# A change to a kernel

A Trainium2 kernel in raw Bass. Each change is traced through the code before it is run; then its result is given, and at the end why.

## The inputs

From the reference program:

~~~python
D_MODEL = 1024
BATCH = 1
SEQ = 256
DEPTH = 2
CTX_LEN = 256
GRID_W = 64
MLA_HEADS = 4
QK_NOPE = 64
QK_ROPE = 32
V_DIM = 64
Q_LORA = 256
KV_LORA = 128
ATTN_W = MLA_HEADS * V_DIM
Q_BLOCK = 128
ROPE_BASE = 10000.0
AXIS_DIM = QK_ROPE // 2
AXIS_FREQS = AXIS_DIM // 2
CONV_W = 256
CONV_K = 31
FOURIER_W = 256
FOURIER_GROUPS = 4
FOURIER_GDIM = FOURIER_W // FOURIER_GROUPS
SGU_W = 256
SGU_GROUPS = 4
SGU_GDIM = SGU_W // SGU_GROUPS
CHUNK = 128
MIX_W = ATTN_W + CONV_W + FOURIER_W + SGU_W
Q_OFF = 0
KV_OFF = Q_OFF + Q_LORA
ROPE_OFF = KV_OFF + KV_LORA
CONV_OFF = ROPE_OFF + QK_ROPE
FOUR_OFF = CONV_OFF + 2 * CONV_W
SGU_OFF = FOUR_OFF + FOURIER_W
GATE_OFF = SGU_OFF + 2 * SGU_W
IN_DIM = GATE_OFF + MIX_W
RMS_EPS = 1e-6
LN_EPS = 1e-5
N_MIX_HEADS = 16
HEAD_DIM = D_MODEL // N_MIX_HEADS
N_HEADS_DIL = 6
DILATED_PAIRS = ((128, 1), (512, 4), (2048, 16))
N_HEADS_DIFF = 4
DIFF_QK_DIM = HEAD_DIM // 2
N_HEADS_SB = 6
D_IN = sum(IN_SIZES)
D_FF = 2816
NORM_EPS = 1e-6
def setup_inputs(seed=0):
    out = dict(first_inputs(seed))
    for name, value in second_inputs(seed + 1).items():
        if name != "x":
            out[name + "_2"] = value
    return out
def setup_inputs(seed=0):
    import zlib
    import numpy as np
    out = dict(_drawn_inputs(seed))
    spreads = {}
    factors = {'ctx': 4.5,
     'b_ada': 3.865,
     'norm_g': 5.325,
     'q_norm_g': 8.0,
     'kv_norm_g': 8.0,
     'conv_b': 8.0,
     'conv_ln_g': 8.0,
     'conv_ln_b': 35.131,
     'b_pw': 25.939,
     'b_fourier': 23.341,
     'sgu_ln_g': 8.0,
     'sgu_ln_b': 8.0,
     'diff_subln_gain_2': 14.577}
    for name, (base, spread) in spreads.items():
        noise = np.random.default_rng([zlib.crc32(name.encode()), seed]).standard_normal(out[name].shape)
        drawn = base * np.exp(spread * noise) if base else spread * noise
        out[name] = __import__('jax').numpy.asarray(drawn.astype(out[name].dtype))
    for name, factor in factors.items():
        out[name] = (out[name] * factor).astype(out[name].dtype)
    return out
~~~

## The kernel

This version passes the check below. Parts that the changes do not touch are left out, as marked.

~~~python
from contextlib import ExitStack
import numpy as np
import concourse.bass as bass
from concourse import mybir
F32 = mybir.dt.float32
F32R = mybir.dt.float32r
ACT = mybir.ActivationFunctionType
ALU = mybir.AluOpType
AXX = mybir.AxisListType.X
P = 128
D = 1024
KD = D // P
T = 256
TT = 512
RMS_EPS = 1e-6
# ... lines 16 to 24 left out
FG_DIM = 64
# ... lines 26 to 31 left out
N_DIL, N_DIFF, N_SB = 6, 4, 6
FF = 2816
FFN_PAIRS = FF // (2 * P)
FFN_CHUNKS = FF // P
FFN_SLOTS = 3 * FFN_PAIRS
# ... lines 37 to 44 stand in the diff
        self.nc, self.ctx, self.table = nc, ctx, table
        self.sems, self.counts = {}, {}
    def sem(self, stage):
        if stage not in self.sems:
            self.sems[stage] = self.ctx.enter_context(self.nc.semaphore(stage))
        return self.sems[stage]
    def done(self, stage, *key):
        s = self.sem(stage)
        self.counts[stage] = self.counts.get(stage, 0) + 1
        self.table[(stage,) + key] = self.counts[stage]
        return s, 1
    def at(self, stage, *key):
        return self.sem(stage), self.table.get((stage,) + key, 1)
def constants():
# ... lines 59 to 66 left out
    scale = 1.0 / np.sqrt(T * FG_DIM)
# ... lines 68 to 127 left out
PROJ2, PB2 = [], {}
for s, (_, kind, blocks) in enumerate(MIX_SLOTS):
# ... lines 130 to 133 left out
for _, kind, blocks, _ in PROJ2:
# ... lines 135 to 139 left out
def program(nc, I, out, table):
    ctx = ExitStack()
    with ctx:
        def sb(name, shape, scope=ctx, dt=F32):
            return scope.enter_context(nc.sbuf_tensor(name, shape, dt))
        M = Marks(nc, ctx, table)
        done, at = M.done, M.at
# ... lines 147 to 151 left out
        X = sb("residual", [P, 2, D])
# ... lines 153 to 157 left out
        stat = sb("stat", [P, 64])
        eps = sb("eps", [P, 4])
        gain_row = sb("gain_row", [P, D])
        ytmp = sb("scaled_out", [P, 2, 512])
        norm_row, norm_diag = ytmp[:, 0, 0:T], ytmp[:, 1, 0:T]
        lam_in = sb("lambda_in", [P, 2, 128])
        lamv = sb("lambda", [P, 2, 8])
        first = ctx.enter_context(ExitStack())
# ... lines 166 to 203 left out
        U = carve(1024).rearrange("p (j n) -> p j n", j=2)
# ... lines 205 to 213 left out
        XN2 = sb("x_scaled_2", [P, 2, D])
# ... lines 215 to 218 left out
        hbuf = sb("hidden", [P, 2, T])
        sgate = sb("silu_gate", [P, 2, T])
        gsum = sb("gate_sum", [P, 2, T])
# ... lines 222 to 231 left out
        unread = sgate[:, :, :].rearrange("p a b -> p (a b)")
# ... lines 233 to 242 left out
        B = [ctx.enter_context(nc.psum_tensor(f"bank{i}", [P, 512], F32)) for i in range(8)]
        slot_loaded = [M.sem(f"slot{i}_loaded") for i in range(RING)]
        s_silu, s_h, s_hh, s_hl = (M.sem(n) for n in ("silu_ready", "hidden_ready", "hidden_high_ready", "hidden_low_ready"))
        s_added, s_gate, s_up = M.sem("gate_parts_added"), M.sem("gate_sum_ready"), M.sem("up_sum_ready")
        s_high, s_low, s_used = (M.sem(n) for n in ("unit_high_ready", "unit_low_ready", "unit_used"))
# ... lines 248 to 258 left out
        def add(name, items):
# ... lines 260 to 282 left out
        SITES = [("ffn", 0), ("mix", 0), ("ffn", 1), ("ffn", 2), ("mix", 1), ("ffn", 3)]
        for kind, n in SITES:
# ... lines 285 to 291 left out
        UNITS2, unit_base = [], []
        for kind, n in SITES:
# ... lines 294 to 323 left out
        def step(v, j, per):
            return v if j is None else j * per + v
        def y_out(i, t, hf):
            return (s_used, unit_base[i + 1]) if (t, hf) == (1, 1) else at("y_ready", "site", i, t, hf)
        def unit_source(U):
            n, half, kind = UNITS2[U]
# ... lines 330 to 357 left out
        def _(sp):
# ... lines 359 to 376 left out
            def ffn(idx):
# ... lines 378 to 406 left out
        def _(pool):
# ... lines 408 to 486 left out
        def _(act):
# ... lines 488 to 527 left out
            def layer(L):
# ... lines 529 to 609 left out
                for j in range(2):
                    act.wait_ge(*at("conv_centred", L, j))
                    A(sq[:, j, 0:nq], cacc[:, j, 0:nq], ACT.Square).then_inc(*done("conv_square", L, j))
# ... lines 613 to 615 left out
                A(stat[:, 40:40 + nq // P], stat[:, 33:33 + 2 * (nq // P):2], ACT.Sqrt, bias=eps[:, 1:2]).then_inc(*done("v_root", L))
                act.wait_ge(*at("conv_var", L))
                act.wait_ge(*at("q_latent", L, 1))
                A(rq[:, 0, 0:nq], B[5][:, 0:nq], ACT.Sqrt, bias=eps[:, 1:2], scale=1.0 / 256).then_inc(*done("conv_root", L))
                gate_silu(3)
                gate_silu(4)
                for q in range(2):
                    act.wait_ge(*at("conv_normalised", L, q))
                    A(csg[:, q, 0:nq], cacc[:, q, 0:nq], ACT.Silu, scale=vT[:, L, R_CLG + q:R_CLG + q + 1], bias=vT[:, L, R_CLB + q:R_CLB + q + 1]).then_inc(*done("conv_act", L, q))
# ... lines 625 to 644 left out
                def weights(i):
                    seg, h, par = UNITS[i] + (i % 2,)
                    keys = TT if seg == 0 else T
                    for qt in range(2):
                        act.wait_ge(*at("neg_max", L, seg, h, qt))
                        A(Pm[par][:, qt, 0:keys], B[qt][:, 0:keys], ACT.Exp, bias=stat[:, 16 + 2 * par + qt:17 + 2 * par + qt], accum_out=stat[:, 20 + 2 * par + qt:21 + 2 * par + qt]).then_inc(*done("exp_ready", L, seg, h, qt))
# ... lines 651 to 656 left out
                UNITS = [(seg, h) for seg in range(nq // T) for h in range(HEADS)]
# ... lines 658 to 678 left out
            def high(U, j=None):
                act.wait_ge(*at_slot(UNITS2[U][0], j))
                if U >= SPLIT:
                    act.wait_ge(s_used, step(U - SPLIT + 1, j, 6))
                A(unit_in(WH, U), unit_source(U), ACT.Copy).then_inc(s_high, 1)
            layer(0)
            layer(1)
            A(stat[:, 60:61], eps[:, 0:1], ACT.Sqrt)
            act.wait_ge(*at("attn", 1, 0, 1))
            for unit in range(EARLY):
                high(unit)
            for t in range(2):
                for hf in range(2):
                    cut = slice(hf * 512, (hf + 1) * 512)
                    act.wait_ge(*x_half(1, t, hf))
                    A(XN2[:, t, cut], X[:, t, cut], ACT.Square, accum_out=stat[:, 2 * t + hf:2 * t + hf + 1]).then_inc(*done("final_squares", t, hf))
                    if hf == 0:
                        act.wait_ge(*at("final_squares", t, 0))
# ... lines 697 to 730 stand in the diff
                    if SITES[i][0] == "ffn":
                        act.wait_ge(*at("eps_scaled", i))
                    for hf in range(2):
                        act.wait_ge(*y_out(i, t, hf))
                        A(unread, B[4 + 2 * t + hf][:, :], ACT.Square, accum_out=stat[:, 32 + 2 * t + hf:33 + 2 * t + hf]).then_inc(*done("y_squares", i, t, hf))
                        if hf == 0:
                            act.wait_ge(*at("y_squares", i, t, 0))
                            A(stat[:, 36 + t:37 + t], stat[:, 32 + 2 * t:33 + 2 * t], ACT.Identity, bias=e, scale=by).then_inc(*done("y_squares", i, t, "scaled"))
                    act.wait_ge(*at("y_squares", i, t, 1))
                    A(stat[:, 38 + t:39 + t], stat[:, 33 + 2 * t:34 + 2 * t], ACT.Sqrt, bias=stat[:, 36 + t:37 + t], scale=by).then_inc(*done("y_root", i, t))
            def ffn(i, n):
                f0 = n * FFN_CHUNKS
                def silu(par, ready, free):
                    act.wait_ge(s_gate, ready)
                    if free is not None:
                        act.wait_ge(s_h, free)
                    A(sgate[:, par, :], gsum[:, par, :], ACT.Silu).then_inc(s_silu, 1)
                def hidden_high(par, ready, used, j=None):
                    act.wait_ge(s_h, ready)
                    if used is not None:
                        act.wait_ge(s_used, step(used + 1, j, 6))
                    A(HBH[:, par, :], hbuf[:, par, :], ACT.Copy).then_inc(s_hh, 1)
# ... lines 753 to 758 stand in the diff
                hidden_high(1, f0 + 2, None)
                high(a + 8)
                high(a + 9)
                high(a + 10)
                last_pair = a + 5 + 6 * (FFN_PAIRS - 2)
                def pair(a, f, j=None):
                    split = [U for U in range(a + 6, a + 12) if U < last_pair + 5]
                    for U in split[0:1]:
                        high(U, j)
                    silu(0, step(f + 1, j, 2), step(f - 1, j, 2))
                    hidden_high(0, step(f + 1, j, 2), a - 1, j)
                    for U in split[1:4]:
                        high(U, j)
                    silu(1, step(f + 2, j, 2), step(f, j, 2))
                    hidden_high(1, step(f + 2, j, 2), a + 2, j)
                    for U in split[4:]:
                        high(U, j)
# ... lines 776 to 791 left out
            def mix(i, n):
                u0 = unit_base[i]
                def projected(first, end):
                    for unit, kind, blocks, tiles in PROJ2[first:end]:
                        if 1 not in tiles:
                            continue
                        for q in range(len(blocks)):
                            high(u0 + unit + q + SPLIT)
# ... lines 800 to 809 left out
                def fractions(*heads):
# ... lines 811 to 813 left out
                    for h in heads:
                        act.wait_ge(*at("z_part", "abs", n, h))
                        A(ZE[:, h, :], ZE[:, h, :], ACT.Exp, scale=-1.0).then_inc(*done("z_part", "exp", n, h))
# ... lines 817 to 839 left out
                projected(18, 20)
                fractions(2, 3)
                projected(20, 22)
                act.wait_ge(*at("ob_sum", n))
                A(unread, B[4][:, :], ACT.Copy).then_inc(*done("ob_part", "copied", n))
                fractions(4, 5)
                for h in range(N_SB):
                    act.wait_ge(*at("z_part", "exp", n, h))
                    A(ZE[:, h, :], ZE[:, h, :], ACT.Ln, bias=1.0).then_inc(*done("z_part", "ln", n, h))
                projected(22, 24)
                act.wait_ge(*at("ob_part", "copied", n))
                A(unread, unread, ACT.Sqrt, bias=eps[:, 0:1]).then_inc(*done("ob_part", "root", n))
                for h in range(N_SB):
                    if h == 4:
                        high(u0 + 30)
                        high(u0 + 31)
# ... lines 856 to 862 stand in the diff
                if i == 1:
                    for m in range(2):
                        act.wait_ge(*at("lambda_part", "sums", m))
                        A(lamv[:, m, 2:4], lamv[:, m, 0:2], ACT.Exp).then_inc(*done("lambda_exp", m))
                (ffn if kind == "ffn" else mix)(i, n)
                site_tail(i)
        @block.vector
        def _(dve):
            TS, STT, TTn, CP = dve.tensor_scalar, dve.scalar_tensor_tensor, dve.tensor_tensor, dve.tensor_copy
            dve.wait_ge(*at("vec_transposed"))
            CP(vT[:, :, :], B[0][:, 0:384].rearrange("p (b n) -> p b n", b=3)).then_inc(*done("vec_T", 0))
            def scale_rows(site, tiles):
                for t in tiles:
                    dve.wait_ge(*at("rms_ready", *site, t))
                    dve.reciprocal(stat[:, 12 + t:13 + t], stat[:, 8 + t:9 + t]).then_inc(*done("inverse", "rms", *site, t))
                    dve.wait_ge(*at("inverse", "rms", *site, t))
                    if site == ("b1", 1):
                        dve.wait_ge(*at("y_ready", "b1", 0, 3 if t == 3 else 2, 1))
                    TS(XN(t), xt(t), stat[:, 12 + t:13 + t], None, ALU.mult).then_inc(*done("x_scaled", *site, t))
            def biased(m, b0, b1, stage):
                c = 64 * m + 2 * b0
                TTn(ada[:, m, b0:b1, :], B[7][:, c:c + 2 * (b1 - b0)].rearrange("p (b v) -> p b v", v=2), vT[:, m, b0:b1].unsqueeze(2).to_broadcast([P, b1 - b0, 2]), ALU.add).then_inc(*done(stage, m))
            def modulation(L):
# ... lines 886 to 893 left out
                STT(adag[:, :, :], ada[:, L, 8:16, :], 1.0, vT[:, L, R_NORM:R_NORM + 8].unsqueeze(2).to_broadcast([P, 8, 2]), ALU.add, ALU.mult).then_inc(*done("ada_ready", L))
            def split_low(u):
                dve.wait_ge(*at("first_high", "weight", u))
                TTn(first_low(u), first_raw(u), first_high(u).bitcast(F32), ALU.subtract).then_inc(*done("first_low", "weight", u))
            def branch_low(b):
                dve.wait_ge(*at("first_high", "branch", b))
                TTn(SGL[:, b, :], SG[:, b, :], SGH[:, b, :].bitcast(F32), ALU.subtract).then_inc(*done("first_low", "branch", b))
            def layer(L):
# ... lines 902 to 908 left out
                for c in range(1, KD, 2):
                    dve.wait_ge(*at("x_T", "b1", L, c))
                    TS(hT[:, c, 0:T], B[XB[L][c]][:, 0:T], adag[:, c, 0:1], ada[:, L, c, 0:1], ALU.mult, ALU.add)
                    TS(hT[:, c, T:TT], B[XB[L][c]][:, T:TT], adag[:, c, 1:2], ada[:, L, c, 1:2], ALU.mult, ALU.add).then_inc(*done("hT_ready_dve", "b1", L, c))
                    if L == 0 and c == 1:
                        split_low(1)
                    if L == 0:
                        for q in (c - 1, c):
                            dve.wait_ge(*at("first_high", "input", q))
                            dve.wait_ge(*at("hT_ready_act" if q % 2 == 0 else "hT_ready_dve", "b1", 0, q))
                            TTn(hL[:, q, :], hT[:, q, :], hH[:, q, :].bitcast(F32), ALU.subtract).then_inc(*done("first_low", "input", q))
# ... lines 920 to 936 left out
                TTn(krot[NOPE:QK, 0:T], B[6][NOPE:QK, 0:T], rcos, ALU.mult).then_inc(*done("key_rope", "cos", L))
                CP(krot[NOPE:QK, T:TT], B[6][NOPE:QK, T:TT]).then_inc(*done("key_rope", "copied", L))
                TTn(ropet[NOPE:QK, 0:T], B[7][NOPE:QK, 0:T], rsin, ALU.mult).then_inc(*done("key_rope", "sin", L))
                dve.wait_ge(*at("key_rope", "cos", L))
                dve.wait_ge(*at("key_rope", "sin", L))
                TTn(krot[NOPE:QK, 0:T], krot[NOPE:QK, 0:T], ropet[NOPE:QK, 0:T], ALU.add).then_inc(*done("key_rope", "ready", L))
# ... lines 943 to 1026 left out
                UNITS = [(seg, h) for seg in range(nq // T) for h in range(HEADS)]
                def row_max(i):
                    seg, h, par = UNITS[i] + (i % 2,)
                    for qt in range(2):
                        dve.wait_ge(*at("scores", L, seg, h, qt))
                        dve.reduce_max(stat[:, 16 + 2 * par + qt:17 + 2 * par + qt], B[qt][:, 0:TT if seg == 0 else T], AXX, negate=True).then_inc(*done("neg_max", L, seg, h, qt))
                def row_scale(i):
                    seg, h, par = UNITS[i] + (i % 2,)
# ... lines 1035 to 1037 left out
                    dve.reciprocal(stat[:, 24 + 2 * par:26 + 2 * par], stat[:, 20 + 2 * par:22 + 2 * par]).then_inc(*done("inverse", "p", L, seg, h))
                    dve.wait_ge(*at("inverse", "p", L, seg, h))
                    for qt in range(2):
                        TS(Pm[par][:, qt, 0:keys], Pm[par][:, qt, 0:keys], stat[:, 24 + 2 * par + qt:25 + 2 * par + qt], None, ALU.mult).then_inc(*done("p_ready", L, seg, h, qt))
                def gated_heads(p):
# ... lines 1043 to 1046 left out
                    TTn(sl, src, sl, ALU.mult).then_inc(*done("attn_ready", L, seg, j))
# ... lines 1048 to 1071 left out
                for t in range(nt):
                    for hf in range(2):
# ... lines 1074 to 1079 left out
                        TTn(ytmp[:, hf, :], B[YB[L][t, hf]][:, :], GB[:, t // 2, hf * 512:(hf + 1) * 512], ALU.mult).then_inc(*done("out_scaled", "b1", L, t, hf))
                        if (t, hf) in ADDED[L]:
                            x = xt(t)[:, hf * 512:(hf + 1) * 512]
                            dve.wait_ge(*at("out_scaled", "b1", L, t, hf))
                            TTn(x, x, ytmp[:, hf, :], ALU.add).then_inc(*done("x_added", L, t, hf))
# ... lines 1085 to 1088 left out
            def conv_steps(L):
                nseg = 2 if L == 0 else 1
                for k in range(CONV_K):
                    for j in range(2):
# ... lines 1093 to 1095 left out
                        if k == 0:
                            dve.wait_ge(*at("glu_ready", L, j))
                            TS(accv, src, w, vT[:, L, R_CB + j:R_CB + j + 1], ALU.mult, ALU.add).then_inc(*done("conv_tap", L, j, k))
                        else:
                            dve.wait_ge(*at("conv_tap", L, j, k - 1))
                            STT(accv, src, w, accv, ALU.mult, ALU.add).then_inc(*done("conv_tap", L, j, k))
                    yield
            def low(U, j=None):
                dve.wait_ge(s_high, step(U + 1, j, 6))
                TTn(unit_in(WL, U), unit_source(U), unit_in(WH, U).bitcast(F32), ALU.subtract).then_inc(s_low, 1)
            layer(0)
            layer(1)
            dve.wait_ge(M.sem("final_loaded"), 16)
            for t in range(2):
                dve.wait_ge(*at("final_root", t))
                dve.reciprocal(stat[:, 12 + t:13 + t], stat[:, 8 + t:9 + t]).then_inc(*done("inverse", "final", t))
                dve.wait_ge(*at("inverse", "final", t))
                for hf in range(2):
                    cut = slice(hf * 512, (hf + 1) * 512)
                    STT(X[:, t, cut], X[:, t, cut], stat[:, 12 + t:13 + t], gain_row[:, cut], ALU.mult, ALU.mult).then_inc(*done("final_scaled", t, hf))
            def lambdas():
                dve.wait_ge(M.sem("base_loaded"), 64)
                for m in range(2):
                    for q in range(2):
                        last = dve.tensor_tensor_reduce(out=S2[:, m, q * 32:q * 32 + 32], in0=lam_in[:, m, q * 64:q * 64 + 32], in1=lam_in[:, m, q * 64 + 32:q * 64 + 64], scale=1.0, scalar=0.0, op0=ALU.mult, op1=ALU.add, accum_out=lamv[:, m, q:q + 1])
                    last.then_inc(*done("lambda_part", "sums", m))
                for m in range(2):
                    init = LAM_INIT[m]
                    dve.wait_ge(*at("lambda_exp", m))
                    STT(lamv[:, m, 4:5], lamv[:, m, 3:4], init, lamv[:, m, 2:3], ALU.subtract, ALU.subtract).then_inc(*done("lambda_part", "ready", m))
                    TS(lamv[:, m, 5:6], vT[:, 2, R_SUB + m:R_SUB + m + 1], 1.0 - init, None, ALU.mult).then_inc(*done("lambda_part", "gain", m))
            def site_norm(i):
                for c in range(KD):
# ... lines 1129 to 1145 stand in the diff
                    dve.wait_ge(M.sem("gain_loaded"), 16 * (i + 1))
                    cut = slice(hf * 512, (hf + 1) * 512)
                    TTn(XN2[:, t, cut], B[4 + 2 * t + hf][:, :], gain_row[:, cut], ALU.mult).then_inc(*done("y_gained", i, t, hf))
                def update(t):
                    dve.wait_ge(*at("y_root", i, t))
# ... lines 1151 to 1153 left out
                    for hf in range(2):
                        cut = slice(hf * 512, (hf + 1) * 512)
                        dve.wait_ge(*at("y_gained", i, t, hf))
                        STT(X[:, t, cut], XN2[:, t, cut], sc, X[:, t, cut], ALU.mult, ALU.add).then_inc(*done("x_new", i, t, hf))
                for t in range(2):
                    gained(t, 0)
                    gained(t, 1)
# ... lines 1161 to 1185 stand in the diff
                low(a + 7)
                hidden_low(1, f0 + 2)
                low(a + 8)
                low(a + 9)
                low(a + 10)
# ... lines 1191 to 1207 stand in the diff
                with dve.Fori(0, FFN_PAIRS - 3) as j:
                    pair(a + 5, f0 + 2, j)
                pair(a + 5 + 6 * (FFN_PAIRS - 3), f0 + FFN_CHUNKS - 4)
                a, f = last_pair, f0 + FFN_CHUNKS - 2
                gate_sum(0, a + 1, f + 1)
# ... lines 1213 to 1221 stand in the diff
                hidden_low(1, f + 2)
                for U in ahead[2:]:
# ... lines 1224 to 1230 stand in the diff
                        src = B[PB2["v", b]][:, :].rearrange("p (t b n) -> p t b n", t=2, b=2)
                        dst = FV[:, :, :].rearrange("p t (b n) -> p t b n", n=P)[:, :, b:blocks[1] + 1:blocks[1] - b, :]
                        for t in range(2):
                            last = TS(dst[:, t], src[:, t], stat[:, 12 + t:13 + t], None, ALU.mult)
                        last.then_inc(*done("v2_ready", n, b))
# ... lines 1236 to 1248 stand in the diff
                    if u >= 2:
                        dve.wait_ge(*at("exp2_ready", n, u - 2))
                    for qt, (a, w) in enumerate(((0, P), (P, T))):
                        last = dve.tensor_tensor_reduce(out=S2[:, u % 2, a:a + w], in0=B[u % 2][:, a:a + w], in1=alibi[:, hd, a:a + w], scale=-1.0, scalar=-NEG, op0=ALU.add, op1=ALU.min, accum_out=stat[:, 16 + 2 * (u % 2) + qt:17 + 2 * (u % 2) + qt])
                    last.then_inc(*done("neg_max2", n, u))
                def unit_norm(u):
# ... lines 1255 to 1258 left out
                    if second:
                        TS(stat[:, 58:60], stat[:, 54 + 2 * (u % 2):56 + 2 * (u % 2)], lamv[:, n, 4:5], None, ALU.mult).then_inc(*done("lambda_part", "scaled", n, u))
                        dve.wait_ge(*at("lambda_part", "scaled", n, u))
                        dve.wait_ge(*at("p2_ready", n, u - 1))
                        for qt, (a, w) in enumerate(((0, P), (P, T))):
                            last = STT(SS[:, u % 4, a:a + w], SS[:, u % 4, a:a + w], stat[:, 58 + qt:59 + qt], SS[:, (u - 1) % 4, a:a + w], ALU.mult, ALU.add)
# ... lines 1265 to 1268 left out
                def split_out(b, src, stage):
                    CP(HH[:, b, :], src).then_inc(*done("o_part", n, "high", b))
                    dve.wait_ge(*at("o_part", n, "high", b))
                    TTn(HL[:, b, :], src, HH[:, b, :].bitcast(F32), ALU.subtract).then_inc(*done(stage, n, b))
# ... lines 1273 to 1280 left out
                def softplus(h):
                    dve.wait_ge(*at("z_part", "ln", n, h))
                    if h < 4:
                        STT(ZP[:, h, :], B[Z_BANK[h]][:, 0:384], 0.0, ZE[:, h, :], ALU.max, ALU.add).then_inc(*done("softplus_ready", n, h))
                    else:
                        dve.wait_ge(*at("z_positive", n, h))
                        TTn(ZP[:, h, :], ZP[:, h, :], ZE[:, h, :], ALU.add).then_inc(*done("softplus_ready", n, h))
                def log_weight(h):
                    dve.wait_ge(*at("z_less_sum", n, h))
                    STT(ZE[:, h, :], B[h % 4][:, 0:384], 0.0, gap, ALU.min, ALU.add).then_inc(*done("log_weight", n, h))
                def normed(b):
                    dve.wait_ge(*at("ob_part", "root", n))
                    dve.reciprocal(sgate[:, b, :], sgate[:, b, :]).then_inc(*done("ob_inverse", n, b))
                    dve.wait_ge(*at("ob_inverse", n, b))
                    dve.wait_ge(*at("lambda_part", "gain", n))
                    STT(OB2[:, b, :], OB2[:, b, :], lamv[:, n, 5:6], sgate[:, b, :], ALU.mult, ALU.mult).then_inc(*done("o_part", n, "normed", b))
                    dve.wait_ge(*at("o_part", n, "normed", b))
                    split_out(3 + b, OB2[:, b, :], "o_ready")
                def kept(b):
                    dve.wait_ge(*at("ob_ready", n, b))
                    dve.wait_ge(s_used, u0 + 24)
                    split_out(b, OB[:, b, :], "o_ready")
# ... lines 1303 to 1340 stand in the diff
                log_weight(0)
                log_weight(1)
                softplus(4)
                softplus(5)
# ... lines 1345 to 1347 left out
                low(u0 + 28)
                low(u0 + 29)
                normed(0)
                log_weight(4)
                log_weight(5)
                normed(1)
                stick(0)
                low(u0 + 30)
# ... lines 1356 to 1362 stand in the diff
                if i == 1:
                    lambdas()
                (ffn if kind == "ffn" else mix)(i, n)
                site_tail(i)
        @block.tensor
        def _(pe):
            mm, tr = pe.matmul, pe.transpose
            readers = {b: [] for b in range(8)}
            def hand_over(b, *reads):
                old, readers[b] = readers[b], list(reads)
                return old
# ... lines 1374 to 1415 left out
            def layer(L):
# ... lines 1417 to 1682 left out
                UNITS = [(seg, h) for seg in range(nq // T) for h in range(HEADS)]
# ... lines 1684 to 1782 left out
            def site_norm(i):
                def warm(count):
                    for _ in range(count):
                        mm(B[0][:, :], ident, KB[:, 0:512], start=True, stop=True)
                def turned(t, chunks):
                    for c in chunks:
                        half = c // 6
                        if t == 0 and half == 0:
                            for r in hand_over(X_BANK[c], ("input_ready", i, c if c < 4 else c + 2)):
                                pe.wait_ge(*at(*r))
                        pe.wait_ge(*(at("x_new", i - 1, t, c // 4) if i else at("final_scaled", t, c // 4)))
                        last = tr(B[X_BANK[c]][:, half * T + t * P:half * T + (t + 1) * P], X[:, t, c * P:(c + 1) * P], ident)
                        if t and (c < 4 or half):
                            last.then_inc(*done("x_T", "site", i, c if c < 4 else c - 2))
                for r in hand_over(0):
                    pe.wait_ge(*at(*r))
                warm(1 if i else WARM)
                turned(0, (0, 1, 2, 3))
                warm(1)
                turned(0, (4, 5, 6, 7))
                turned(1, (0, 1, 2, 3, 4, 6, 5, 7))
# ... lines 1804 to 1813 left out
            def feature_major(o, U, site=None):
                for k in range(KD):
                    if site is not None:
                        input_part(site, k)
                    last = three(o, lambda x: unit_in(W[x], U)[:, k, :], lambda y: H[y][:, k, :], k == 0, k == KD - 1)
                return last
# ... lines 1820 to 1826 left out
            def ffn(i, n):
                f0 = n * FFN_CHUNKS
                def gate_up(par, U, free, j=None, site=None):
                    if free is not None:
                        pe.wait_ge(s_h, free)
                    for q in range(2):
                        pe.wait_ge(s_low, step(U + q + 1, j, 6))
                        wide_product(B[2 * par + q], U + q, site if q == 0 else None).then_inc(s_used, 1)
                def down_row(par, U, t, first, final):
                    for hf in range(2):
                        last = three(B[4 + 2 * t + hf][:, :], lambda x: HB[x][:, par, t * P:(t + 1) * P], lambda y: W[y][:, U % SPLIT, hf * 512:(hf + 1) * 512], first, final)
                        if final and (t, hf) != (1, 1):
                            last.then_inc(*done("y_ready", "site", i, t, hf))
                    return last
                def down(par, U, ready, first, j=None):
                    pe.wait_ge(s_hl, ready)
                    pe.wait_ge(s_low, step(U + 1, j, 6))
                    for t in range(2):
                        last = down_row(par, U, t, first, False)
                    last.then_inc(s_used, 1)
                a = unit_base[i]
                for r in hand_over(0) + hand_over(1):
                    pe.wait_ge(*at(*r))
                gate_up(0, a, f0 if n else None, None, i)
                norm_sum(i)
                for r in hand_over(2) + hand_over(3):
                    pe.wait_ge(*at(*r))
# ... lines 1854 to 1860 stand in the diff
                    gate_up(0, a, step(f - 1, j, 2), j)
                    down(1, a + 2, step(f, j, 2), False, j)
                    gate_up(1, a + 3, step(f, j, 2), j)
                    down(0, a + 5, step(f + 1, j, 2), False, j)
                with pe.Fori(0, FFN_PAIRS - 3) as j:
                    pair(a + 5, f0 + 2, j)
# ... lines 1867 to 1873 stand in the diff
                        pe.wait_ge(s_hl, f + 1 + par)
                        pe.wait_ge(s_low, a + 6 + par)
                        last = down_row(par, a + 5 + par, t, False, par == 1)
                        if t:
                            last.then_inc(s_used, 1)
            def mix(i, n):
                u0 = unit_base[i]
                def product(unit, kind, blocks, tiles):
                    U, b = u0 + unit, blocks[0]
                    if kind == "qk":
                        for r in hand_over(PB2[kind, b], ("qk_ready", n, b)):
                            pe.wait_ge(*at(*r))
                        pe.wait_ge(s_low, U + 1)
                        feature_major(B[PB2[kind, b]][:, 0:T], U, i if unit == 0 else None).then_inc(s_used, 1)
                    else:
                        if 0 in tiles:
                            for r in hand_over(PB2[kind, b], ("v2_ready", n, b)):
                                pe.wait_ge(*at(*r))
                        pe.wait_ge(s_low, U + 2)
                        wide = [w[:, U % SPLIT:U % SPLIT + 2, :].rearrange("p u (k n) -> p k u n", k=8) for w in W]
                        for t in tiles:
                            o = B[PB2[kind, b]][:, t * T:(t + 1) * T].rearrange("p (u n) -> p u n", u=2)
                            for k in range(KD):
                                last = three(o, lambda x: H[x][:, k, t * P:(t + 1) * P], lambda y: wide[y][:, k], k == 0, k == KD - 1)
                        if 1 in tiles:
                            last.then_inc(s_used, 2)
# ... lines 1900 to 1978 left out
                def out_rows(k, tiles=(0, 1)):
                    U = u0 + 24 + k
                    pe.wait_ge(s_low, U + 1)
                    pe.wait_ge(*at("o_ready", n, k))
                    for t in tiles:
                        for hf in range(2):
                            last = three(B[4 + 2 * t + hf][:, :], lambda x: H[x][:, k, t * P:(t + 1) * P], lambda y: W[y][:, U % SPLIT, hf * 512:(hf + 1) * 512], k == 0, k == KD - 1)
                            if k == KD - 1 and (t, hf) != (1, 1):
                                last.then_inc(*done("y_ready", "site", i, t, hf))
                    if 1 in tiles:
                        last.then_inc(s_used, 1)
# ... lines 1990 to 2026 left out
                for b in range(2):
                    last = mm(B[4][:, b * T:(b + 1) * T], heads2, sgate[:, b, :], start=True, stop=True)
                last.then_inc(*done("ob_sum", n))
                z((4, 5), Z_BANK[4:6], SEEN)
                products(22, 24)
# ... lines 2032 to 2038 stand in the diff
                out_rows(1)
                z((4, 5), (0, 1), AGAIN)
                less_sums(4, 5)
                out_rows(2)
# ... lines 2043 to 2053 left out
            for i, (kind, n) in enumerate(SITES):
# ... lines 2055 to 2089 left out
~~~

## The check

Each version is built for the chip and then run in the instruction-level simulator with its race detector on. The run must end, and the outputs must be finite and agree with the reference within bounds. A version can fail by a data race, a semaphore race, a deadlock, NaN or inf, wrong values, a read of memory that it has not written, or a refusal by the build. The simulator fills memory that was never written with NaN and refuses most reads of bytes that still belong to an earlier tile.

## Change 1, to the kernel above

~~~diff
--- before.py
+++ after.py
@@ -37,8 +37,8 @@
 NEG = -1.0e30
 RING = 3
 SPLIT = 6
-EARLY = 3
-WARM = 12
+EARLY = 4
+WARM = 6
 X_BANK = (4, 5, 2, 3, 6, 7, 6, 7)
 class Marks:
     def __init__(self, nc, ctx, table):
@@ -697,34 +697,29 @@
                         A(stat[:, 28 + t:29 + t], stat[:, 2 * t:2 * t + 1], ACT.Identity, bias=eps[:, 0:1], scale=1.0 / D).then_inc(*done("final_squares", t, "scaled"))
                 act.wait_ge(*at("final_squares", t, 1))
                 A(stat[:, 8 + t:9 + t], stat[:, 2 * t + 1:2 * t + 2], ACT.Sqrt, bias=stat[:, 28 + t:29 + t], scale=1.0 / D).then_inc(*done("final_root", t))
-            def x_mean(i, t):
+            def x_square(i, t, hf):
+                act.wait_ge(*(at("x_new", i - 1, t, hf) if i else at("final_scaled", t, hf)))
+                A(XN2[:, t, hf * 512:(hf + 1) * 512], X[:, t, hf * 512:(hf + 1) * 512], ACT.Square, accum_out=stat[:, 2 * t + hf:2 * t + hf + 1]).then_inc(*done("sum_squares", "site", i, t, hf))
+            def site_norm(i):
                 for hf in range(2):
-                    act.wait_ge(*(at("x_new", i - 1, t, hf) if i else at("final_scaled", t, hf)))
-                    A(unread, X[:, t, hf * 512:(hf + 1) * 512], ACT.Square, accum_out=stat[:, 2 * t + hf:2 * t + hf + 1]).then_inc(*done("sum_squares", "site", i, t, hf))
-                    act.wait_ge(*at("sum_squares", "site", i, t, hf))
-                    if hf == 0:
-                        A(stat[:, 4 + t:5 + t], stat[:, 2 * t:2 * t + 1], ACT.Identity, bias=eps[:, 0:1], scale=1.0 / D).then_inc(*done("sum_squares", "site", i, t, "scaled"))
-                act.wait_ge(*at("sum_squares", "site", i, t, "scaled"))
-                A(stat[:, 6 + t:7 + t], stat[:, 2 * t + 1:2 * t + 2], ACT.Identity, bias=stat[:, 4 + t:5 + t], scale=1.0 / D).then_inc(*done("x_mean", i, t))
-            def site_norm(i):
-                x_mean(i, 0)
+                    x_square(i, 0, hf)
                 for c in range(KD):
                     act.wait_ge(*at("x_T", "site", i, c if c < 4 else 4 + c % 2))
                     if c >= 6:
                         act.wait_ge(*at("input_ready", i, c - 2))
                     half = c // 6
                     A(HH[:, c, :], B[X_BANK[c]][:, half * T:(half + 1) * T], ACT.Copy, scale=vT[:, 2, R_PRE + 8 * i + c:R_PRE + 8 * i + c + 1]).then_inc(*done("input_high", i, c))
-                high(unit_base[i] + 3)
-                x_mean(i, 1)
-                for t in range(2):
-                    act.wait_ge(*at("x_mean", i, t))
+                for hf in range(2):
+                    x_square(i, 1, hf)
+                act.wait_ge(*at("x_mean", "ready", i))
                 A(stat[:, 8:10], stat[:, 6:8], ACT.Sqrt).then_inc(*done("rms_ready", "site", i))
+                high(unit_base[i] + 4)
                 if SITES[i][0] == "ffn":
                     A(stat[:, 60:61], eps[:, 0:1], ACT.Silu)
-                high(unit_base[i] + 4)
                 act.wait_ge(*at("norm_sum", i))
                 A(norm_row, B[4][:, 0:T], ACT.Copy).then_inc(*done("norm_row", i))
-                high(unit_base[i] + 5)
+                if SITES[i][0] == "mix":
+                    high(unit_base[i] + 5)
             def site_tail(i):
                 for t in range(2):
                     e, by = (stat[:, 10 + t:11 + t], 4.0 / D) if SITES[i][0] == "ffn" else (eps[:, 0:1], 1.0 / D)
@@ -753,6 +748,7 @@
                 a = unit_base[i]
                 silu(0, f0 + 1, f0 if n else None)
                 hidden_high(0, f0 + 1, None)
+                high(a + 5)
                 silu(1, f0 + 2, f0 if n else None)
                 high(a + 6)
                 high(a + 7)
@@ -856,7 +852,7 @@
                     act.wait_ge(*at("log_weight", n, h))
                     A(ZP[:, h, :], ZE[:, h, :], ACT.Exp).then_inc(*done("weight_ready", n, h))
                 A(stat[:, 60:61], eps[:, 0:1], ACT.Sqrt)
-                for U in range(u0 + 32, u0 + 35):
+                for U in range(u0 + 32, u0 + 32 + EARLY):
                     high(U)
             for i, (kind, n) in enumerate(SITES):
                 site_norm(i)
@@ -1129,17 +1125,22 @@
                     half = c // 6
                     dve.wait_ge(*at("input_high", i, c))
                     STT(HL[:, c, :], B[X_BANK[c]][:, half * T:(half + 1) * T], vT[:, 2, R_PRE + 8 * i + c:R_PRE + 8 * i + c + 1], HH[:, c, :].bitcast(F32), ALU.mult, ALU.subtract).then_inc(*done("input_ready", i, c))
-                low(unit_base[i] + 3)
+            def inverse(i):
+                for t in range(2):
+                    for hf in range(2):
+                        dve.wait_ge(*at("sum_squares", "site", i, t, hf))
+                TTn(stat[:, 6:8], stat[:, 0:4:2], stat[:, 1:4:2], ALU.add).then_inc(*done("x_mean", "sum", i))
+                dve.wait_ge(*at("x_mean", "sum", i))
+                TS(stat[:, 6:8], stat[:, 6:8], 1.0 / D, eps[:, 0:1], ALU.mult, ALU.add).then_inc(*done("x_mean", "ready", i))
+                if SITES[i][0] == "ffn":
+                    dve.wait_ge(*at("x_mean", "ready", i))
+                    TS(stat[:, 10:12], stat[:, 6:8], 4 * RMS_EPS, None, ALU.mult).then_inc(*done("eps_scaled", i))
                 dve.wait_ge(*at("rms_ready", "site", i))
                 dve.reciprocal(stat[:, 12:14], stat[:, 8:10]).then_inc(*done("inverse", "rms", "site", i))
                 dve.wait_ge(*at("inverse", "rms", "site", i))
                 for t in range(2):
                     last = TS(norm_diag[:, t * P:(t + 1) * P], ident, stat[:, 12 + t:13 + t], None, ALU.mult)
                 last.then_inc(*done("norm_diag", i))
-                if SITES[i][0] == "ffn":
-                    TS(stat[:, 10:12], stat[:, 6:8], 4 * RMS_EPS, None, ALU.mult).then_inc(*done("eps_scaled", i))
-                for unit in range(4, SPLIT):
-                    low(unit_base[i] + unit)
             def site_tail(i):
                 def gained(t, hf):
                     dve.wait_ge(*at("y_squares", i, t, hf))
@@ -1161,25 +1162,38 @@
                     update(t)
             def ffn(i, n):
                 f0 = n * FFN_CHUNKS
-                def gate_sum(par, used, ready, j=None):
+                def gate_parts(par, used, j=None):
                     dve.wait_ge(s_used, step(used, j, 6))
                     dve.reduce_sum(gsum[:, par, :], B[2 * par][:, :].rearrange("p (h n) -> p n h", h=2), AXX).then_inc(s_added, 1)
-                    dve.wait_ge(s_added, ready)
+                def gate_scaled(par, ready, j=None):
+                    dve.wait_ge(s_added, step(ready - n, j, 2))
                     TTn(gsum[:, par, :], gsum[:, par, :], norm_row, ALU.mult).then_inc(s_gate, 1)
-                def product(par, used, ready, j=None):
+                def gate_sum(par, used, ready, j=None):
+                    gate_parts(par, used, j)
+                    gate_scaled(par, ready, j)
+                def up_parts(par, used, j=None):
                     dve.wait_ge(s_used, step(used, j, 6))
                     dve.reduce_sum(hbuf[:, par, :], B[2 * par + 1][:, :].rearrange("p (h n) -> p n h", h=2), AXX).then_inc(s_up, 1)
-                    dve.wait_ge(s_up, ready)
-                    dve.wait_ge(s_silu, ready)
+                def multiplied(par, ready, j=None):
+                    dve.wait_ge(s_up, step(ready - n, j, 2))
+                    dve.wait_ge(s_silu, step(ready, j, 2))
                     TTn(hbuf[:, par, :], hbuf[:, par, :], sgate[:, par, :], ALU.mult).then_inc(s_h, 1)
+                def product(par, used, ready, j=None):
+                    up_parts(par, used, j)
+                    multiplied(par, ready, j)
                 def hidden_low(par, ready):
                     dve.wait_ge(s_hh, ready)
                     TTn(HBL[:, par, :], hbuf[:, par, :], HBH[:, par, :].bitcast(F32), ALU.subtract).then_inc(s_hl, 1)
                 a = unit_base[i]
+                gate_parts(0, a + 1)
+                inverse(i)
+                up_parts(0, a + 2)
+                low(a + 4)
                 dve.wait_ge(*at("norm_row", i))
-                gate_sum(0, a + 1, f0 + 1)
-                product(0, a + 2, f0 + 1)
+                gate_scaled(0, f0 + 1)
+                multiplied(0, f0 + 1)
                 hidden_low(0, f0 + 1)
+                low(a + 5)
                 gate_sum(1, a + 3, f0 + 2)
                 low(a + 6)
                 product(1, a + 4, f0 + 2)
@@ -1191,17 +1205,17 @@
                 last_pair = a + 5 + 6 * (FFN_PAIRS - 2)
                 def pair(a, f, j=None):
                     split = [U for U in range(a + 6, a + 12) if U < last_pair + 5]
-                    gate_sum(0, a + 1, step(f + 1, j, 2), j)
+                    gate_sum(0, a + 1, f + 1, j)
                     for U in split[0:1]:
                         low(U, j)
-                    product(0, a + 2, step(f + 1, j, 2), j)
+                    product(0, a + 2, f + 1, j)
                     hidden_low(0, step(f + 1, j, 2))
                     for U in split[1:3]:
                         low(U, j)
-                    gate_sum(1, a + 4, step(f + 2, j, 2), j)
+                    gate_sum(1, a + 4, f + 2, j)
                     for U in split[3:4]:
                         low(U, j)
-                    product(1, a + 5, step(f + 2, j, 2), j)
+                    product(1, a + 5, f + 2, j)
                     hidden_low(1, step(f + 2, j, 2))
                     for U in split[4:]:
                         low(U, j)
@@ -1213,9 +1227,12 @@
                 product(0, a + 2, f + 1)
                 hidden_low(0, f + 1)
                 low(a + 5)
-                gate_sum(1, a + 3, f + 2)
+                dve.wait_ge(s_used, a + 3)
+                TTn(gsum[:, 1, :], B[2][:, 0:T], norm_row, ALU.mult).then_inc(s_gate, 1)
                 low(a + 6)
-                product(1, a + 4, f + 2)
+                dve.wait_ge(s_used, a + 4)
+                dve.wait_ge(s_silu, f + 2)
+                TTn(hbuf[:, 1, :], B[3][:, 0:T], sgate[:, 1, :], ALU.mult).then_inc(s_h, 1)
                 ahead = range(a + 7, min(len(UNITS2), a + 7 + EARLY))
                 for U in ahead[:2]:
                     low(U)
@@ -1224,7 +1241,8 @@
                     low(U)
             def mix(i, n):
                 u0 = unit_base[i]
-                def evicted(unit, kind, blocks):
+                def evicted(k):
+                    unit, kind, blocks, _ = PROJ2[k]
                     b = blocks[0]
                     if kind == "v":
                         dve.wait_ge(s_used, u0 + unit + 2)
@@ -1236,13 +1254,6 @@
                     else:
                         dve.wait_ge(s_used, u0 + unit + 1)
                         STT(FQ[:, b, :], B[PB2["qk", b]][:, 0:T], QKSC[b], norm_row, ALU.mult, ALU.mult).then_inc(*done("qk_ready", n, b))
-                def projected(first, end):
-                    for unit, kind, blocks, tiles in PROJ2[first:end]:
-                        if 1 not in tiles:
-                            continue
-                        evicted(unit, kind, blocks)
-                        for q in range(len(blocks)):
-                            low(u0 + unit + q + SPLIT)
                 def unit_bias(u):
                     hd = u if u < N_DIL else N_DIL + (u - N_DIL) // 2
                     dve.wait_ge(*at("scores2", n, u))
@@ -1303,38 +1314,73 @@
                 def stick(b):
                     dve.wait_ge(*at("attn3", n, 2 * b + 1))
                     split_out(5 + b, B[SB_OUT[b]][:, 0:T], "o_ready")
+                inverse(i)
                 dve.wait_ge(*at("norm_row", i))
-                projected(0, 4)
+                evicted(0)
+                evicted(1)
+                low(u0 + 4)
+                low(u0 + 5)
+                evicted(2)
+                low(u0 + 6)
+                evicted(3)
+                low(u0 + 7)
                 if n == 0:
                     dve.wait_ge(M.sem("alibi_loaded"), 16)
                 dve.wait_ge(*at("lambda_part", "ready", n))
                 pair(0)
-                projected(4, 6)
+                low(u0 + 8)
+                low(u0 + 9)
+                evicted(4)
+                evicted(5)
+                low(u0 + 10)
                 pair(1)
-                projected(6, 8)
+                low(u0 + 11)
+                evicted(7)
+                low(u0 + 12)
                 pair(2)
                 head_out(0)
-                projected(8, 10)
+                low(u0 + 13)
+                evicted(8)
+                evicted(9)
+                low(u0 + 14)
                 head_out(1)
                 pair(3)
-                projected(10, 12)
+                low(u0 + 15)
+                evicted(11)
+                low(u0 + 16)
                 pair(4)
                 head_out(2)
-                projected(12, 14)
+                low(u0 + 17)
+                evicted(12)
+                evicted(13)
+                low(u0 + 18)
                 pair(5)
-                projected(14, 16)
+                low(u0 + 19)
+                evicted(15)
+                low(u0 + 20)
                 pair(6)
                 head_out(3)
-                projected(16, 20)
+                low(u0 + 21)
+                evicted(16)
+                evicted(17)
+                low(u0 + 22)
+                low(u0 + 23)
+                evicted(18)
+                evicted(19)
+                low(u0 + 24)
                 head_out(4)
-                projected(20, 22)
+                low(u0 + 25)
+                evicted(20)
+                evicted(21)
+                low(u0 + 26)
                 for h in (4, 5):
                     dve.wait_ge(*at("z_part", "abs", n, h))
                     TS(ZP[:, h, :], B[Z_BANK[h]][:, 0:384], 0.0, None, ALU.max).then_inc(*done("z_positive", n, h))
+                low(u0 + 27)
                 softplus(0)
                 softplus(1)
                 kept(0)
-                evicted(*PROJ2[23][:3])
+                evicted(23)
                 softplus(2)
                 softplus(3)
                 kept(1)
@@ -1356,7 +1402,7 @@
                 low(u0 + 31)
                 stick(1)
                 stick(2)
-                for U in range(u0 + 32, u0 + 35):
+                for U in range(u0 + 32, u0 + 32 + EARLY):
                     low(U)
             for i, (kind, n) in enumerate(SITES):
                 site_norm(i)
@@ -1854,7 +1900,7 @@
                 gate_up(1, a + 2, f0 if n else None)
                 for t in range(2):
                     for hf in range(2):
-                        for r in hand_over(4 + 2 * t + hf, ("x_new", i, t, hf)):
+                        for r in hand_over(4 + 2 * t + hf, ("y_gained", i, t, hf)):
                             pe.wait_ge(*at(*r))
                 down(0, a + 4, f0 + 1, True)
                 def pair(a, f, j=None):
@@ -1867,7 +1913,10 @@
                 pair(a + 5 + 6 * (FFN_PAIRS - 3), f0 + FFN_CHUNKS - 4)
                 a, f = a + 5 + 6 * (FFN_PAIRS - 2), f0 + FFN_CHUNKS - 2
                 gate_up(0, a, f - 1)
-                gate_up(1, a + 2, f)
+                pe.wait_ge(s_h, f)
+                for q in range(2):
+                    pe.wait_ge(s_low, a + 3 + q)
+                    feature_major(B[2 + q][:, 0:T], a + 2 + q).then_inc(s_used, 1)
                 down(1, a + 4, f, False)
                 for t in range(2):
                     for par in range(2):
@@ -2032,7 +2081,7 @@
                 less_sums(0, 1)
                 for t in range(2):
                     for hf in range(2):
-                        for r in hand_over(4 + 2 * t + hf, ("x_new", i, t, hf)):
+                        for r in hand_over(4 + 2 * t + hf, ("y_gained", i, t, hf)):
                             pe.wait_ge(*at(*r))
                 out_rows(0)
                 less_sums(2, 3)
~~~

### Trace

1. The diff in order.
 - EARLY goes 3→4 and WARM 12→6.
 - ACT `x_mean` becomes `x_square`, writing XN2 and stat[0:4]. ACT `site_norm` now waits `x_mean ready`, and the `high` calls for units 3, 4 and 5 move.
 - ACT `ffn` gains `high(a + 5)`. The ACT mix tail splits EARLY units.
 - DVE `site_norm` loses the reciprocal, the diagonal and its `low` calls. A new `inverse(i)` holds stat[6:8], [8:12], [12:14], norm_diag and the `x_mean` semaphore.
 - DVE `gate_sum`/`product` are split, with waits of `ready - n`. The last chunk is read from B[2]/B[3] columns 0:T.
 - DVE mix interleaves `evicted(k)` and `low` by hand.
 - PE hand_over for banks 4–7 names `y_gained`. The last gate/up chunk uses `feature_major`.

2. Does Square into XN2 race? At site i, `x_square` waits `x_new(i-1,t,hf)`, whose STT was the last reader of XN2[t,cut]. At an ffn site the next writer is `gained(i)`. DVE has by then waited all four `sum_squares` inside `inverse(i)`. Ordered.

3. Statistics. stat[0:4:2] is columns 0 and 2, and stat[1:4:2] is columns 1 and 3, so the sum gives t=0 and t=1. The `TS` multiplies by 1/D and adds eps[:,0:1], as the old Identity steps did. One immediate plus one [P,1] pointer scalar is legal, and the read after write is covered by the wait on `("x_mean","sum",i)`. The `x_mean` semaphore now counts 1 and 2 for site 0, and 3 and 4 for site 1.

4. Counts of s_added and s_up. The last chunk no longer increments either, so each ffn adds 21 rather than 22 (FFN_CHUNKS = 22). At ffn n the first value is 21n+1, and `ready - n` = 22n+1-n = 21n+1. In the Fori, `step(ready - n, j, 2)` at j=0 with f=f0+2 gives 21n+3, the third increment. A middle trip j=4 gives 21n+11, and the last trip j=7 gives 21n+17. In the last pair, par 0 wants f0+21-n = 21n+21, which is the final one. s_silu keeps `ready` unshifted and s_gate still increments 22 times. The counts agree.

5. Last chunk. PE waits s_h ≥ f, then s_low ≥ a+3 and a+4 for units a+2 and a+3, and raises s_used to a+3 and a+4. DVE waits exactly those before reading B[2] and B[3]. Each `TTn` has one PSUM input, which the Trainium skill allows for VectorE. The layout inside `unit_in` is left out.

6. Banks 4–7 with `y_gained`. The ACT Square of each bank finishes before `gained`, which waits `y_squares`, so `y_gained` covers both readers. `turned` still waits `x_new` for its data. Sound.

7. ffn at site 0, DVE against ACT. DVE: `site_norm(0)`, then `gate_parts(0, 1)` needs s_used ≥ 1. PE `gate_up(0, 0)` needs s_low 1 and 2, which are early units. The DVE early `low` calls are in left-out lines. DVE then runs `inverse(0)`: ACT has issued four `x_square`s and sits on `x_mean ready` (value 2), which DVE supplies. ACT gives rms_ready, DVE gives norm_diag, PE does norm_sum, ACT writes norm_row. `up_parts(0, 2)` needs s_used 2, raised before norm_sum. `low(4)` needs `high(4)`, issued right after the Sqrt. Site 0 progresses.

8. Mix projections. The hand-written list calls `evicted` for 0–5, 7–9, 11–13, 15–21 and 23, skipping 6, 10, 14 and 22. That is 20 calls; 16 single units plus 4 pairs make 24 units, which fits if the skipped ones are the tile-0 entries. The lows run 4, 5, … 27 in order. At `pair(0)` lows reach 7 with entries up to 3 evicted, and at `pair(6)` they reach 20 with entries up to 15. The PE order around norm_sum is left out.

9. Between `site_norm` and `mix` at site 1, does anything depend on the moved code? The removed DVE lines in `site_norm` did the `rms_ready` wait, the reciprocal and norm_diag before the function returned. The x_mean value itself was formerly made by ACT alone. Now the DVE loop is:
 `site_norm(i)`; `if i == 1: lambdas()`; `(ffn if kind == "ffn" else mix)(i, n)`.
 `inverse(1)` is called only inside `mix`, so after `lambdas()`.

10. `lambdas()` on DVE issues the sums (`lambda_part sums`), then `dve.wait_ge(*at("lambda_exp", m))`, value 1 for m=0. The only printed increment is on ACT: `A(lamv[:, m, 2:4], ..., ACT.Exp).then_inc(*done("lambda_exp", m))`. It stands in the ACT loop under `if i == 1`, after `site_norm(i)`.

11. ACT `site_norm(1)` contains `act.wait_ge(*at("x_mean", "ready", 1))`, value 4 by step 3. Site 0 left the semaphore at 2. Increments 3 and 4 come from `inverse(1)`, behind the DVE wait on lambda_exp. Could another engine supply them? Both `done("x_mean", ...)` calls stand in DVE `inverse`, and the old ACT one was deleted. Could ACT reach the Exp earlier? Its stream is in program order and a wait holds it.

12. The cycle: ACT waits x_mean ≥ 4 from DVE `inverse(1)`; DVE waits lambda_exp ≥ 1 from ACT's Exp; that Exp follows ACT's wait. No timing breaks it. In the version before, ACT computed x_mean itself and DVE only waited rms_ready before `lambdas()`, so it was open there.

13. Remaining: `high` of the fourth early unit in an ffn tail waits s_used ≥ a+5 with a = last_pair, raised by `down(1, a + 4, f)`. That product needs only s_hl f, so it closes. The early write of unit slot 3 at the start depends on the memory layout, which is left out.

14. Weighing: the arithmetic, counters and bank changes hold in the printed lines. The wait cycle at site 1 is certain on every schedule, and nothing printed fails before it. The forecast is that ACT and DVE block each other at the first mix site and the run never ends.

Verdict before the run: it deadlocks (chance of passing: 3 in 100).

### Result

The version deadlocked.

~~~text
DeadlockException: Deadlock detected!
simulate(): machine quiescent with 20 timeline(s) still parked — deadlock:
  Core 0: ACT waits for DVE, DVE waits for ACT.
  The program has branches, so an instruction said to be still to come may never run.
  Core 0: ACT is stuck at I-1387 (Activation, kernel.py:715): x_mean (Sem200) is 2 and must be >= 4. DVE I-3566 (TensorTensor, kernel.py:1132) would add 1, but comes 6 ins
~~~

## Trying a fix

Step 12 found this cycle: ACT's I-1387 is its `x_mean` wait, 2 against 4, and DVE's I-3566 is the first add in `inverse(1)`; the message is cut there. The repair must run `inverse(1)` before `lambdas()`; moving only ACT's Exp ahead would block on `input_high`.

~~~diff
--- before.py
+++ after.py
@@ -1316,4 +1316,6 @@
                     split_out(5 + b, B[SB_OUT[b]][:, 0:T], "o_ready")
                 inverse(i)
+                if i == 1:
+                    lambdas()
                 dve.wait_ge(*at("norm_row", i))
                 evicted(0)
@@ -1407,6 +1409,4 @@
             for i, (kind, n) in enumerate(SITES):
                 site_norm(i)
-                if i == 1:
-                    lambdas()
                 (ffn if kind == "ffn" else mix)(i, n)
                 site_tail(i)
~~~

`inverse(1)` now raises `x_mean` to 4 before DVE waits for `lambda_exp`, so ACT can pass `site_norm(1)` and reach the Exp. The order of the `lambda_part` increments stays. The risk is a fault behind this one: `low(u0 + 4)` now follows the `norm_row` wait, and the PE lines before `norm_sum` in the mix are left out. The reordered projections have not yet run either, so passing is likely but not certain. Chance of passing: 77 in 100.

The patched version passed the check.

The run confirms that the patched version ends within the check's bounds; it was not run on a chip. It cures the fault: the waits and increments stay, only the order changes. Calling `inverse(1)` in the DVE loop just before `lambdas()`, and not again in `mix` at that site, would give the same order. The try is too strict in "must": ACT's Exp could also stand inside `site_norm(1)`, after the loop that raises `input_high` and before the `x_mean` wait, which opens this cycle too (not run). Only a place before the end of that loop would leave DVE blocked on `input_high`. I-1387 itself is the `Sqrt` held by the `x_mean` wait; the message calls it an Activation.

## Why change 1 failed

A wait holds every later instruction of its engine, so an increment that another engine waits for must not stand behind a wait that can be met only by an instruction after that engine's own wait. The rule follows from the code and the message. Before the change, ACT made the mean from its own results. The Trainium skill's page on debugging hangs names unsatisfiable semaphore waits as a cause of hangs, so a chip would hang too (not run).

The trace in hindsight. The forecast was right, and by the true cause. Steps 9 to 12 decided it, with step 3's count.

Step 13 is false in "That product needs only s_hl f": `down(1, a + 4, f, False)` also executes `pe.wait_ge(s_low, step(U + 1, j, 6))`, here s_low ≥ a+5.

Step 12 is false in "DVE only waited rms_ready before `lambdas()`": the earlier DVE `site_norm` also waited `input_high`, and its `low` calls waited s_high. The cycle that step 12 names stands.

Step 2's "At site i, `x_square` waits `x_new(i-1,t,hf)`" does not hold at site 0, where `x_square` waits `final_scaled`.

Step 8's "16 single units plus 4 pairs" rests on the left-out `PROJ2` construction. Steps 5, 7 and 13 mark their left-out lines.

The failing run shows that site 0 was passed. It does not settle the mix order or the later sites; the patched version keeps those lines of the change and passed in the simulator.

To carry over. When a computation moves to another engine or to a later place in an engine's program, list every wait that its engine meets before it. Check that none needs, directly or through other engines, an instruction queued behind a wait for the computation's result, including code that runs at one site only, such as `if i == 1`.
